# A change to a kernel

A Trainium2 kernel in raw Bass for eight cores. Each change is traced through the code before it is run; then its result is given, and at the end why.

## The inputs

From the reference program:

~~~python
D_MODEL = 1024
BATCH = 8
SEQ = 4096
DEPTH = 1
DA_HEADS = 4
DA_V_DIM = D_MODEL // (2 * DA_HEADS)
DA_HEAD_DIM = DA_V_DIM // 2
A_QK = DA_HEADS * 2 * DA_HEAD_DIM
A_V = DA_HEADS * DA_V_DIM
Q_BLOCK = 128
GLA_HEADS = 4
GLA_DV = D_MODEL // (2 * GLA_HEADS)
GLA_DK = GLA_DV // 2
B_QK = GLA_HEADS * GLA_DK
B_V = GLA_HEADS * GLA_DV
GLA_GATE_RANK = 16
GLA_TAU = 16.0
GLA_CHUNK = 64
RMS_EPS = 1e-6
SPLITS = (A_QK, A_QK, A_V, A_V,
          B_QK, B_QK, B_V, B_V, GLA_GATE_RANK,
          D_MODEL, D_MODEL)
D_IN = sum(SPLITS)
kernel_name = 'hybrid_diffattn_gla_gated_merge'
def setup_inputs(seed: int = 0) -> dict:
    key = jax.random.key(seed)
    ks = jax.random.split(key, 16)
    L = DEPTH
    nrm = jax.random.normal
    f32 = jnp.float32
    return {
        'x': nrm(ks[0], (BATCH, SEQ, D_MODEL), f32),
        'g_pre': 1.0 + 0.05 * nrm(ks[1], (L, D_MODEL), f32),
        'w_in': nrm(ks[2], (L, D_MODEL, D_IN), f32) * D_MODEL ** -0.5,
        'lam_q1': 0.1 * nrm(ks[3], (L, DA_HEAD_DIM), f32),
        'lam_k1': 0.1 * nrm(ks[4], (L, DA_HEAD_DIM), f32),
        'lam_q2': 0.1 * nrm(ks[5], (L, DA_HEAD_DIM), f32),
        'lam_k2': 0.1 * nrm(ks[6], (L, DA_HEAD_DIM), f32),
        'g_sub_a': 1.0 + 0.05 * nrm(ks[7], (L, DA_V_DIM), f32),
        'w_alpha': nrm(ks[8], (L, GLA_GATE_RANK, B_QK), f32) * GLA_GATE_RANK ** -0.5,
        'b_alpha': 0.1 * nrm(ks[9], (L, B_QK), f32),
        'g_sub_b': 1.0 + 0.05 * nrm(ks[10], (L, GLA_DV), f32),
        'w_up_a': nrm(ks[11], (L, A_V, D_MODEL), f32) * A_V ** -0.5,
        'w_up_b': nrm(ks[12], (L, B_V, D_MODEL), f32) * B_V ** -0.5,
        'w_out': nrm(ks[13], (L, D_MODEL, D_MODEL), f32) * D_MODEL ** -0.5,
        'g_post': 1.0 + 0.05 * nrm(ks[14], (L, D_MODEL), f32),
    }
~~~

## The kernel

This version passes the check below. Parts that the changes do not touch are left out, as marked.

~~~python
import math
from contextlib import ExitStack
import numpy as np
import ml_dtypes
import concourse.bass as bass
import concourse.mybir as mybir
from concourse.bass_utils import run_bass_kernel_spmd
F32 = mybir.dt.float32
BF16 = mybir.dt.bfloat16
AF = mybir.ActivationFunctionType
ALU = mybir.AluOpType
AX = mybir.AxisListType
S = 4096
D = 1024
T = 512
NT = S // T
# ... lines 17 to 19 left out
SLOPES = [2.0 ** (-8.0 * (h + 1) / 4) for h in range(4)]
C_QA, C_KA, C_VA, C_ZA, C_QB, C_VB, C_ZB, C_LR, C_GA, C_GB = 0, 512, 1024, 1536, 2048, 2560, 3072, 3584, 3600, 4624
W_QA, W_KA, W_VA, W_ZA, W_QK, W_VB, W_ZB, W_G, W_U, W_O = 0, 1, 2, 3, 4, 5, 6, 7, 11, 13
PLAIN_COL = {W_QA: C_QA, W_KA: C_KA, W_VA: C_VA, W_ZA: C_ZA, W_QK: C_QB, W_VB: C_VB, W_ZB: C_ZB}
# ... lines 24 to 29 stand in the diff
TURN_A = lambda t: 1 <= t < NT - 1
# ... lines 31 to 36 stand in the diff
        self.pool = pool
        self.seq = seq
        self.i = None
        self.users = []
        self.left = 0
# ... lines 42 to 50 stand in the diff
        self.stream = None
        self.work = {}
        self.early_key = None
        self.pools, self.fifo, self.made, self.given, self.base, self.limit = {}, {}, {}, {}, {}, {}
# ... lines 55 to 63 left out
    def at(self, *stream):
        self.stream = stream
    def buf(self, pool):
        self.made[pool] += 1
        return _Buf(pool, self.made[pool] - 1)
    def op(self, alts, fn, reads=(), writes=(), dma=None, nbytes=0, mode=None, atom=None, claim=(), after=(), table=None):
        o = _Op()
        o.alts, o.fn, o.eng = alts, fn, None
        o.is_dma, o.nbytes = dma is not None, nbytes
        o.sem, o.val, o.needs_inc = dma, 0, o.is_dma
        o.idx, o.mode, o.atom, o.table = len(self.ops), mode, atom, table
        o.stream = self.stream
# ... lines 76 to 82 stand in the diff
            if w is not None:
                deps[w.idx] = (w, 0)
        for k in writes:
            for r in self.readers.get(k, ()):
                deps.setdefault(r.idx, (r, 1))
            w = self.last_writer.get(k)
            if w is not None and deps.get(w.idx, (w, 9))[1] != 0:
                deps[w.idx] = (w, 2)
        deps.pop(o.idx, None)
        o.deps = list(deps.values())
        pre = {}
# ... lines 94 to 99 left out
        o.pre = [r for i, r in pre.items() if i not in deps]
# ... lines 101 to 119 left out
    def schedule(self):
        ops = self.ops
        free = dict.fromkeys(ENGS, 0.0)
# ... lines 123 to 144 left out
        def place(pool):
            best, bt = None, 0.0
            late = self.limit[pool] is not None and self.given[pool] >= self.limit[pool]
            for i, b in enumerate(pools[pool][:self.base[pool]] if late else pools[pool]):
                if b is None:
                    return i, 0.0
                if b.left == 0:
                    t = max(u.fin for u in b.users) + SEM_LAT
                    if best is None or t < bt:
                        best, bt = i, t
            return best, bt
        while len(order) < len(ops):
            best = None
            placed = {}
            for e in ENGS:
                ef = free[e]
                for o in avail[e]:
# ... lines 162 to 169 left out
                    for b in o.bufs:
                        if b.i is None:
# ... lines 172 to 177 left out
                            if i is None:
# ... lines 179 to 181 left out
                        else:
                            for u in b.before:
                                if u.fin + SEM_LAT > st:
# ... lines 185 to 193 stand in the diff
            for b in o.bufs:
                if b.i is None:
                    i, _t = place(b.pool)
                    old = pools[b.pool][i]
                    b.before = list(old.users) if old is not None else ()
                    b.i = i
                    pools[b.pool][i] = b
# ... lines 201 to 206 stand in the diff
            occ, tail = o.alts[e]
            if e == "pe" and o.mode != pe_mode:
                st += 0.1
                pe_mode = o.mode
            if e == "act" and o.table is not None and o.table != table:
                st += 1.29
                table = o.table
# ... lines 214 to 220 stand in the diff
            if e == "pe" and o.atom is not None:
                if lock is None:
                    lock, lock_left = o.atom, atoms[o.atom]
# ... lines 224 to 226 left out
            order.append(o)
            for s in o.succ:
                s.nleft -= 1
                if s.nleft == 0:
                    r = 0.0
                    for d, _ in s.deps:
                        if d.eng == "pe" and "pe" in s.alts:
                            t = d.start
                        elif "pe" in s.alts:
                            t = d.fin + 0.11
                        else:
                            t = d.fin + SEM_LAT
                        r = max(r, t)
                    s.ready = r
                    for a in s.alts:
# ... lines 242 to 247 stand in the diff
        for e in ENGS:
            for x in avail[e][:5]:
                print(e, x.idx, [(b.pool, b.seq, b.i) for b in x.bufs])
    def bodies(self, sem_of):
        ops = self.ops
        def waits(o, d, kind):
            if d.is_dma or d.eng != o.eng:
                return True
            return o.eng in ("act", "dve", "pool")
        for o in ops:
# ... lines 258 to 262 left out
        for o in ops:
            if o.is_dma:
                name = o.sem()
                dcnt[name] = dcnt.get(name, 0) + 16
                o.sem, o.val = sem_of(name), dcnt[name]
            elif o.needs_inc:
                cnt[o.eng] += 1
                o.sem, o.val = sem_of(o.eng), cnt[o.eng]
# ... lines 271 to 273 left out
        for n, o in enumerate(ops):
            kn = known[o.eng]
            need = []
            for d in sorted((d for d, kind in o.deps if waits(o, d, kind)), key=lambda d: -at_issue[d.idx][0]):
                if kn.get(id(d.sem), 0) >= d.val:
                    continue
                need.append((d.sem, d.val))
# ... lines 281 to 283 left out
                kn[id(d.sem)] = max(kn.get(id(d.sem), 0), d.val)
            waits_of[o.idx] = need
            at_issue[o.idx] = (n, dict(kn) if o.needs_inc else None)
        def make(eng_name):
            my_ops = [o for o in ops if o.eng == eng_name]
            def body(e):
                for o in my_ops:
                    need = {}
                    for sem, v in waits_of[o.idx]:
                        need[id(sem)] = (sem, max(v, need.get(id(sem), (None, 0))[1]))
# ... lines 294 to 302 left out
def _dve(n, rate=1.0, scalars=0):
    return (0.068 + 0.06 * scalars + n / rate / 960.0, 0.095)
# ... lines 305 to 308 left out
def _build(ntiles=NT):
    nc = bass.Bass("TRN2", target_bir_lowering=False, dynamic_dma_scratch_size=1024)
    def din(name, shape, dt=F32):
        return nc.dram_tensor(name, shape, dt, kind="ExternalInput").ap()
# ... lines 313 to 325 left out
    wsc = nc.dram_tensor("wsc", [NCHUNK, 128, 4096], BF16).ap()
    with ExitStack() as es:
# ... lines 328 to 331 left out
        KT = SB("KT", [128, 4, S], BF16)
        V = SB("V", [128, 4 * NT, 4, 130], BF16)
        NW = 3
        NWX = 2
        vx = V[:, 2 * NT:4 * NT, :, :].rearrange("p g h c -> p (g h c)")
        wbuf = [SB(f"wbuf{i}", [128, 4096], BF16) for i in range(NW)] + [vx[:, i * 4096:(i + 1) * 4096] for i in range(NWX)]
        wlr = SB("wlr", [128, 8, 32], BF16)
        walpha = SB("walpha", [128, 256], BF16)
        xr = [SB(f"xr{i}", [128, 1024], F32) for i in range(2)]
        xa = [SB(f"xa{i}", [128, 1024], F32) for i in range(2)] + xr
        hT = [SB(f"hT{i}", [128, 8, T], BF16) for i in range(2)]
        QT = [SB(f"QT{i}", [128, 4, T], BF16) for i in range(2)]
# ... lines 344 to 374 left out
        eft = SB("eft", [128, 8], F32)
# ... lines 376 to 387 left out
        wlr_st = tmp[1][:, 0:128].rearrange("p (kc c) -> p kc c", kc=8)
        walpha_st = tmp[1][:, 128:384]
        NSTG = 8
        stg = [KT[:, i // 2, 2048 + (i % 2) * 1024:2048 + (i % 2 + 1) * 1024].bitcast(F32) for i in range(NSTG)]
        sqk = SB("sqk", [128, 2, T], BF16)
        block2 = SB("block2", [128, 2, 32], BF16)
        ones = SB("ones", [128, 128], BF16)
        norm = SB("norm", [128, NT + 2], F32)
        okay = SB("okay", [128, 1], BF16)
        flag = SB("flag", [128, 1], mybir.dt.int32)
        qk = PSM("qk", [128, 4, 512], F32)
# ... lines 399 to 406 stand in the diff
            sems = {}
            def sem_of(name):
# ... lines 409 to 420 stand in the diff
                return P.op({"sp": (0.38, 0.0)}, lambda e: e.dma_start(out=fn_out(), in_=src), reads=reads, writes=writes, dma=sem,
                            nbytes=nbytes)
            def copy(out_f, in_f, reads, writes, n, psum=True, bf_in=False, engs=("dve", "act")):
                alts = {}
                if "dve" in engs:
                    alts["dve"] = _dve(n, (2.0 if bf_in else 1.0) if psum else 2.0)
                if "act" in engs:
                    alts["act"] = _act(n, psum)
                if "pool" in engs:
                    alts["pool"] = _pool(n)
                def fn(e):
                    if e is nc.scalar:
                        return e.activation(out=out_f(), in_=in_f(), func=AF.Copy)
                    return e.tensor_copy(out=out_f(), in_=in_f())
# ... lines 435 to 441 stand in the diff
                return P.op(_pe(n), lambda e: e.matmul(out=out_f(), lhsT=lf(), rhs=rf(), start=start, stop=stop, **kw),
                            reads=reads, writes=writes, mode=mode, atom=atom, claim=claim, after=after)
            def transpose(out_f, in_f, reads, writes, after=()):
                return P.op(_pe(128), lambda e: e.transpose(out=out_f(), in_=in_f(), identity=ident[:]), reads=list(reads) + ["ident"],
                            writes=writes, mode="full", after=after)
            consts = ((ident[:], ident_d, "ident", 0), (smalls[:], smalls_d, "smalls", 0),
                      (eft[:], ef_d, "eft", 1), (lamv, lamv_d, "lamv", 1), (tri4[:], tri_d, "tri4", 1),
                      (rmask[:], rmask_d, "rmask", 1), *((walpha_st[32 * j:32 * j + 16, :], w_alpha, f"wast{j}", 1) for j in range(4)),
# ... lines 450 to 462 stand in the diff
            b_lam.i, b_w.i = 0, 1
            P.pools["tmp"][0], P.pools["tmp"][1] = b_lam, b_w
            def small(eng, n, fn, reads, writes):
                return P.op({eng: _pool(n) if eng == "pool" else (_act(n) if eng == "act" else _dve(n))}, fn, reads=reads, writes=writes)
# ... lines 467 to 472 left out
            if near:
# ... lines 474 to 504 left out
            small("dve", 128, lambda e: e.tensor_tensor(out=wlr[:, :, 0:16], in0=wlr_st, in1=smalls[:, 0:8].unsqueeze(2).to_broadcast([128, 8, 16]),
                                                        op=ALU.mult), ["wlrst", "smalls", "wlzero", b_w], ["wlr"])
            def fill(t):
                P.at(t, t + 1, "fill")
            converted = set()
            WB = [-0.2] * 3 + [0.5] * 4 + [1.5] * 8
            def piece(w, k, c, src, rearr, scale, skey):
                b = P.buf("stg")
                P.op({"sp": (0.38, 0.0)}, lambda e: e.dma_start(out=stg[b.i] if rearr is None else stg[b.i].rearrange("p (a c) -> p a c", a=rearr), in_=src),
                     writes=[b], dma=lambda: f"stg{b.i}", nbytes=262144, claim=[w])
                def fn(e):
                    dst = wbuf[w.i][:, k * 512:(k + 1) * 512]
# ... lines 517 to 523 stand in the diff
                    P.op({"sp": (0.38, 0.0)}, lambda e: e.dma_start(out=wbuf[w.i][:, :], in_=wsc[c]), reads=[f"wsc{c}"],
                         writes=[(w, k) for k in range(8)], dma=lambda: f"wld{w.i}", nbytes=1 << 20)
                    return w
                converted.add(c)
                for k in range(8):
                    if c in PLAIN_COL:
                        src = w_in[k * 128:(k + 1) * 128, PLAIN_COL[c]:PLAIN_COL[c] + 512]
                        piece(w, k, c, src, None, (scq if c == W_QA else smalls)[:, k:k + 1], ["scq" if c == W_QA else "smalls"])
                    elif c < W_U:
                        j = c - W_G
                        src = w_in[k * 128:(k + 1) * 128, C_GA:C_GA + 2048].rearrange("p (two c) -> p two c", two=2)[:, :, j * 256:(j + 1) * 256]
                        piece(w, k, c, src, 2, smalls[:, k:k + 1], ["smalls"])
                    elif c < W_O:
                        ab, kc, j = k // 4, k % 4, c - W_U
                        src = w_up[ab][kc * 128:(kc + 1) * 128, j * 512:(j + 1) * 512]
                        piece(w, k, c, src, None, scu[:, ab:ab + 1], [f"scu{ab}"])
                    else:
# ... lines 541 to 551 stand in the diff
                       reads if kc in (0, n - 1) else [], [b] + (list(last) if kc == n - 1 else []), mode=mode, claim=claim if kc == 0 else (),
                       after=after if kc == 0 else ())
            def wk(w):
                return [(w, k) for k in range(8)]
            def fm(w, t, col, b, claim=(), after=(), last=()):
                group(b, 8, wk(w) + [f"hT{t % 2}_{s}" for s in range(4)], lambda kc: wbuf[w.i][:, kc * 512 + col:kc * 512 + col + 128],
                      lambda kc: hT[t % 2][:, kc, :], claim=claim, after=after, last=last)
# ... lines 559 to 571 stand in the diff
                    P.op({"dve": _dve(1)}, lambda e, st=st: e.tensor_scalar(out=statA[st.i][:, 1:2], in0=statA[st.i][:, 0:1], scalar1=1.0 / D, scalar2=EPS,
                                                                           op0=ALU.mult, op1=ALU.add), reads=[st], writes=[(st, 1)])
                    P.op({"pool": (0.45, 0.1)}, lambda e, st=st: e.tensor_tensor(out=statA[st.i][:, 2:3], in0=statA[st.i][:, 1:2], in1=mhalf[:, 0:1], op=ALU.pow),
                         reads=[(st, 1), "mhalf"], writes=[(st, 2)])
                    P.op({"dve": _dve(1024, 2.0, 1)}, lambda e, xb=xb, h=h, st=st: e.tensor_scalar(out=hb[h.i][:, :], in0=xa[xb.i][:], scalar1=statA[st.i][:, 2:3],
                                                                                           scalar2=None, op0=ALU.mult),
                         reads=[xb, (st, 2)], writes=[h])
                    if TURN_X(t):
                        turn(lambda s=s: hT[t % 2][:, :, s * 128:(s + 1) * 128], lambda h=h: hb[h.i][:, :], [h], [f"hT{t % 2}_{s}"],
                             lambda h=h: f"th{h.i}", 262144)
                        continue
                    b = P.buf("pg")
                    for kc in range(8):
                        transpose(lambda kc=kc, b=b: ptr(b)[:, kc, :], lambda kc=kc, h=h: hb[h.i][:, kc * 128:(kc + 1) * 128], [h], [b],
                                  after=[f"hT{t % 2}_{s}"])
                    copy(lambda t=t, s=s: hT[t % 2][:, :, s * 128:(s + 1) * 128], lambda b=b: ptr(b), [b], [f"hT{t % 2}_{s}"], 1024, bf_in=True)
# ... lines 588 to 593 left out
            def b_qa(w, t):
                for j in range(4):
                    b = P.buf("pg")
                    fm(w, t, j * 128, b, after=[f"QT{t % 2}_{j}"])
                    copy(lambda j=j: QT[t % 2][:, j, :], lambda b=b: pg[b.i][:], [b], [f"QT{t % 2}_{j}"], 512)
            def b_ka(w, t):
                for j in range(4):
                    b = P.buf("pg")
                    fm(w, t, j * 128, b)
                    copy(lambda j=j: KT[:, j, t * T:(t + 1) * T], lambda b=b: pg[b.i][:], [b], [f"KT{j}_{t}"] + (["stgdone"] if t == 4 else []), 512)
            def b_va(w, t):
                if t == 4:
                    v_ef(1)
# ... lines 607 to 617 stand in the diff
                                            ("sqk", sqk, KT[:, 0:2, t * T:(t + 1) * T], [f"KT{h}_{t}" for h in range(2)])):
                    keys = ["junk0", "junk1"] if key == "sqq" else ["sqk"]
                    P.op({"dve": _dve(1024, 1.0), "act": _act(1024)}, lambda e, dst=dst, src=src: (
                        e.activation(out=dst[:], in_=src, func=AF.Square) if e is nc.scalar else
                        e.tensor_tensor(out=dst[:], in0=src, in1=src, op=ALU.mult)), reads=deps, writes=keys)
                b = P.buf("pg")
                for j in range(4):
                    P.op({"pe": (0.004 if j else 512 / 2400.0 + 0.1, 0.17)}, lambda e, j=j, b=b: e.matmul(
                        out=pg[b.i][32 * j:32 * j + 32, :], lhsT=block2[:, j // 2, :], rhs=(junk, sqk)[j // 2][:, j % 2, :], start=True, stop=True,
                        tile_position=(0, 32 * j)),
                        reads=["junk0", "junk1", "sqk"] + [f"block2{v}{m}" for v in range(2) for m in range(2)] if j == 0 else
                        (["junk0", "junk1", "sqk"] if j == 3 else []), writes=[b], mode="col32", atom=("norm", t))
                P.op({"dve": _dve(512)}, lambda e, b=b: e.tensor_reduce(out=norm[:, t:t + 1], in_=pg[b.i][:, :], axis=AX.X, op=ALU.max),
                     reads=[b], writes=[f"norm{t}"])
            def decide(t):
                P.at(t, t + 1, "norm")
                small("dve", NT, lambda e: e.tensor_reduce(out=norm[:, NT:NT + 1], in_=norm[:, 0:ntiles], axis=AX.X, op=ALU.max),
                      [f"norm{i}" for i in range(ntiles)], ["normx"])
                small("dve", 1, lambda e: e.tensor_scalar(out=okay[:], in0=norm[:, NT:NT + 1], scalar1=NORM_LIMIT, scalar2=None, op0=ALU.is_le),
                      ["normx"], ["okay"])
                b = P.buf("pg")
                mm(lambda b=b: pg[b.i][:, 0:1], ones[:], okay[:], True, True, 1, ["ones", "okay"], [b])
                small("dve", 1, lambda e, b=b: e.tensor_scalar(out=norm[:, NT + 1:NT + 2], in0=pg[b.i][:, 0:1], scalar1=-1.0, scalar2=128.0,
                                                               op0=ALU.mult, op1=ALU.add), [b], ["short"])
                small("dve", 1, lambda e: e.tensor_copy(out=flag[:], in_=norm[:, NT + 1:NT + 2]), ["short"], ["flag"])
# ... lines 643 to 648 stand in the diff
                        ws.append(acquire(c))
                    f(ws[i], t)
                if near:
                    keep = P.stream
                    norms(t)
                    if t == ntiles - 1:
                        decide(t)
                    P.stream = keep
            def stage_za(t):
                w = acquire(W_ZA)
                for s in range(4):
                    silu(w, t, s, szA, "szA")
            def stage_glaproj(t):
                w = acquire(W_VB)
                for s in range(4):
# ... lines 664 to 670 stand in the diff
                        kc = 4 * r + j
                        P.op({"pe": (0.004 if j else 512 / 2400.0 + 0.0025, 0.17)}, lambda e, r=r, j=j, kc=kc, b=b: e.matmul(
                            out=pg[b.i][32 * j:32 * j + 32, :], lhsT=wlr[:, kc, :], rhs=hT[t % 2][:, kc, :], start=r == 0, stop=r == 1,
                            tile_position=(0, 32 * j)),
                            reads=(["wlr"] + [f"hT{t % 2}_{s}" for s in range(4)]) if kc in (0, 7) else [], writes=[b], mode="col32", atom=("lr", t),
                            after=["lrT"] if kc == 0 else [])
                copy(lambda: lrT[:, :], lambda b=b: pg[b.i][:, :], [b], ["lrT"], 512)
                for c in range(2):
                    b = P.buf("pg")
                    mm(lambda b=b: pg[b.i][:], walpha[:, c * 128:(c + 1) * 128], lrT[:, :], True, True, 512, [f"walpha{j}" for j in range(4)] + ["lrT"], [b], after=[f"gl{c}"])
# ... lines 681 to 694 left out
                w = acquire(W_QK)
                for c in range(2):
                    b = P.buf("pg")
                    fm(w, t, c * 128, b, after=[f"qtT{c}", f"gl{c}"])
                    for hh in range(2):
                        p0 = 64 * hh
                        P.op({"dve": _dve(512)}, lambda e, c=c, hh=hh, b=b, p0=p0: e.scalar_tensor_tensor(
                            out=qtT[p0:p0 + 64, c, hh, :], in0=pg[b.i][p0:p0 + 64, :], scalar=0.125, in1=gl[p0:p0 + 64, c, :], op0=ALU.mult,
                            op1=ALU.mult), reads=[b, f"gl{c}"], writes=[f"qtT{c}"])
                for c in range(2):
                    b = P.buf("pg")
# ... lines 706 to 712 stand in the diff
                b = None if TURN_K(t) else P.buf("pg")
                for s in range(0 if TURN_K(t) else 4):
                    for c in range(2):
                        transpose(lambda s=s, c=c, b=b: ptr(b)[:, s * 2 + c, :], lambda s=s, c=c: ktT[:, c, s * 128:(s + 1) * 128],
                                  ["ktT0", "ktT1"], [b], after=["khat0", "khat1"])
                if not TURN_K(t):
                    copy(lambda: khat[:].rearrange("p s c k -> p (s c) k"), lambda b=b: ptr(b), [b], ["khat0", "khat1"], 1024, bf_in=True)
                fill(t)
                w = acquire(W_ZB)
                for s in range(4):
                    silu(w, t, s, szB, "szB")
            def gb_home(t):
                if t == ntiles - 1 and ntiles > 1:
                    return QT[(t + 1) % 2], "gbL", [f"QT{(t + 1) % 2}_{h}" for h in range(4)]
# ... lines 727 to 733 stand in the diff
                    for c in range(2):
                        mm(lambda c=c, bA=bA: pg[bA.i][:, c * 256:(c + 1) * 256], ktT[:, c, sl], qtT[:, c, :, sl], True, True, 256,
                           [f"ktT{c}", f"qtT{c}"], [bA], after=["ATs"])
                    P.op({"dve": _dve(512)}, lambda e, bA=bA: e.tensor_tensor(out=ATs[:], in0=pg[bA.i][:], in1=tri4[:], op=ALU.mult), reads=[bA, "tri4"],
                         writes=["ATs"])
                    bS = P.buf("pg")
                    for c in range(2):
                        mm(lambda c=c, bS=bS: pg[bS.i][:, c * 256:(c + 1) * 256], khat[:, s, c, :], vb[:, s, c * 256:(c + 1) * 256], True, True, 256,
                           [f"khat{c}", f"vb{s}"], [bS], after=["ste0", "ste1"])
                    bO = P.buf("pg")
# ... lines 744 to 783 left out
            def stage_att(t):
# ... lines 785 to 829 left out
                def pv_pair(p):
# ... lines 831 to 834 left out
                    for a in range(2):
                        for kbi, av, off in got:
# ... lines 837 to 839 left out
                            for m in range(2):
                                first = (h, u, a) not in begun
# ... lines 842 to 890 left out
            def gates(t, j, wg):
                for ab in range(2):
                    b = P.buf("pg")
                    ap, keys, claim = tanh_home(t, j, ab)
# ... lines 895 to 899 left out
            def ups(t, j, wu):
                gbh, gbk, _ = gb_home(t)
# ... lines 902 to 913 left out
                for ab, (src, name) in enumerate(((gaT, "gaT"), (gbh, gbk))):
                    b = P.buf("pg")
                    off = ab * 2048 + (j % 4) * 128
                    ap, keys = zs[ab]
                    group(b, 4, [(wu, ab * 4 + kc) for kc in range(4)] + [f"{name}{a}" for a in range(4)],
                          lambda kc, off=off, w=wu: wbuf[w.i][:, off + kc * 512:off + kc * 512 + 128], lambda kc, src=src: src[:, kc, :], after=keys)
# ... lines 920 to 944 left out
            def stage_f(t):
# ... lines 946 to 954 left out
                for s in range(4):
# ... lines 956 to 962 left out
                    for hh in range(2):
                        b, z = P.buf("pg"), P.buf("tmp")
                        zs.append(z)
                        group(b, 8, [f"yT{kc}" for kc in range(8)] + [wo[i][1][2 * k + hh] for i in range(2) for k in range(4)],
                              lambda kc, s=s: yT[:, kc, s * 128:(s + 1) * 128],
                              lambda kc, hh=hh: (wo[kc // 4][0]() if callable(wo[kc // 4][0]) else wo[kc // 4][0])[
# ... lines 969 to 974 left out
                    P.op({"dve": _dve(1)}, lambda e, st=st: e.tensor_tensor(out=statF[st.i][:, 2:3], in0=statF[st.i][:, 0:1], in1=statF[st.i][:, 1:2], op=ALU.add),
                         reads=[(st, 0), (st, 1)], writes=[(st, 2)])
                    P.op({"dve": _dve(1)}, lambda e, st=st: e.tensor_scalar(out=statF[st.i][:, 3:4], in0=statF[st.i][:, 2:3], scalar1=1.0 / D, scalar2=EPS,
                                                                           op0=ALU.mult, op1=ALU.add), reads=[(st, 2)], writes=[(st, 3)])
                    P.op({"pool": (0.45, 0.1)}, lambda e, st=st: e.tensor_tensor(out=statF[st.i][:, 4:5], in0=statF[st.i][:, 3:4], in1=mhalf[:, 0:1], op=ALU.pow),
                         reads=[(st, 3), "mhalf"], writes=[(st, 4)])
                    for hh in range(2):
                        P.op({"dve": _dve(512, 1.0, 1)}, lambda e, hh=hh, xt=xt, st=st, z=zs[hh]: e.scalar_tensor_tensor(
                            out=xt()[:, hh * 512:(hh + 1) * 512], in0=tmp[z.i][:], scalar=statF[st.i][:, 4:5], in1=xt()[:, hh * 512:(hh + 1) * 512],
                            op0=ALU.mult, op1=ALU.add), reads=[zs[hh], (st, 4), xb], writes=[(xb, hh)])
                    P.op({"sp": (0.38, 0.0)}, lambda e, xt=xt, g=g: e.dma_start(out=out[g * 128:(g + 1) * 128, :], in_=xt()[:]),
# ... lines 986 to 1000 stand in the diff
                    P.close("w")
                    P.early_key = None
                if t == ntiles - 1 and ntiles == NT:
                    stage_za(t)
                    stage_glaproj(t)
# ... lines 1006 to 1009 left out
                    P.at(t + 0.4, t + 0.85, "late")
                    wg = None
                    for j in range(4):
                        if j % 2 == 0:
                            wg = acquire(W_G + j // 2)
                        gates(t, j, wg)
# ... lines 1016 to 1026 stand in the diff
                    stage_a(t + 1)
                    fill(t)
# ... lines 1029 to 1036 stand in the diff
        block = es.enter_context(nc.Block())
        def run(name):
            def body(e):
                quick[name](e)
                far = e.value_load(flag[0:1, 0:1])
                with e.If(far != 0):
                    e.drain()
                    e.sem_inc(gate, 1)
                    e.wait_ge(gate, len(ENGS))
# ... lines 1046 to 1095 left out
~~~

## The check

Each version is built for the chip and then run in the instruction-level simulator with its race detector on. The run must end, and the outputs must be finite and agree with the reference within bounds. A version can fail by a data race, a semaphore race, a deadlock, NaN or inf, wrong values, a read of memory that it has not written, or a refusal by the build. The simulator fills memory that was never written with NaN and refuses most reads of bytes that still belong to an earlier tile.

## Change 1, to the kernel above

~~~diff
--- before.py
+++ after.py
@@ -24,6 +24,7 @@
 NCHUNK = 15
 EXP_SHIFT = 20.0
 NORM_LIMIT = 134.0
+ROUNDS = 4
 TURN_X = lambda t: t >= 2
 TURN_K = lambda t: t >= 1
 TURN_B = lambda t: t >= 1
@@ -31,6 +32,7 @@
 REACH = [int((104.0 + 2 * 137.0 / 8 + 127 * s) / (128 * s)) for s in SLOPES]
 ENGS = ("pe", "act", "dve", "pool", "sp")
 SEM_LAT = 0.15
+DMA_US = {1 << 20: 2.8, 1 << 19: 1.55, 1 << 18: 0.9}
 class _Buf:
     __slots__ = ("pool", "seq", "i", "users", "left", "before")
     def __init__(self, pool, seq):
@@ -42,9 +44,10 @@
         self.before = ()
 class _Op:
     __slots__ = ("eng", "alts", "fn", "deps", "bufs", "is_dma", "sem", "val", "needs_inc", "prio", "idx", "mode", "atom", "table",
-                 "stream", "pre", "nleft", "succ", "start", "fin", "ready", "nbytes")
+                 "stream", "pre", "nleft", "succ", "start", "fin", "ready", "nbytes", "due", "heirs")
 class _Prog:
-    def __init__(self):
+    def __init__(self, due=None):
+        self.due = due
         self.ops = []
         self.last_writer = {}
         self.readers = {}
@@ -76,7 +79,8 @@
         o.prio = self.work.get(o.stream, 0.0)
         if "pe" in alts:
             self.work[o.stream] = o.prio + alts["pe"][0]
-        o.succ, o.start, o.fin, o.ready = [], 0.0, 0.0, 0.0
+        o.succ, o.start, o.fin, o.ready, o.heirs = [], 0.0, 0.0, 0.0, []
+        o.due = None if self.due is None else self.due[o.idx]
         deps = {}
         for k in reads:
             w = self.last_writer.get(k)
@@ -185,9 +189,9 @@
                                     st = u.fin + SEM_LAT
                     if not ok:
                         continue
-                    key = (st, o.prio, o.idx)
+                    key = (st, o.prio if e == "pe" or o.due is None else o.due, o.idx)
                     if best is None or key < best[:3]:
-                        best = (st, o.prio, o.idx, o, e)
+                        best = (*key, o, e)
             if best is None: self.report(avail)
             assert best is not None, ("stuck", len(order), [(e, [x.idx for x in avail[e]][:5]) for e in ENGS])
             st, _, _, o, e = best
@@ -201,6 +205,8 @@
                     self.given[b.pool] += 1
                 if b.before:
                     o.deps.extend((u, 1) for u in b.before)
+                    for u in b.before:
+                        u.heirs.append(o)
                 b.left -= 1
             for a in o.alts:
                 avail[a].remove(o)
@@ -214,7 +220,7 @@
             o.eng, o.start = e, st
             free[e] = st + occ
             if o.is_dma:
-                dma_free = max(dma_free, free[e]) + o.nbytes / 300e3
+                dma_free = max(dma_free, free[e]) + DMA_US.get(o.nbytes, o.nbytes / 290e3)
                 o.fin = dma_free + 1.8
             else:
                 o.fin = free[e] + tail
@@ -242,6 +248,17 @@
                         avail[a].append(s)
         self.ops = order
         self.span = max(o.fin for o in order)
+    def needs(self):
+        due = {}
+        end = self.span
+        for o in reversed(self.ops):
+            d = end
+            for s in o.succ + o.heirs:
+                lag = 0.11 if "pe" in s.alts else SEM_LAT
+                d = min(d, (s.start if s.eng == "pe" else due[s.idx]) - lag)
+            occ, tail = o.alts[o.eng]
+            due[o.idx] = d - (o.fin - o.start)
+        return due
     def report(self, avail):
         for nm, bs in self.pools.items():
             print(nm, [(b.seq, b.left, b.users[0].idx) if b else None for b in bs], "given", self.given[nm])
@@ -399,8 +416,8 @@
         acc = [PSM(f"acc{i}", [128, 512], F32) for i in range(2)]
         NPG = 2
         pg = [PSM(f"pg{i}", [128, 512], F32) for i in range(NPG)]
-        def program(tag, near):
-            P = _Prog()
+        def program(tag, near, due=None, dry=False):
+            P = _Prog(due)
             for nm, n in (("pg", NPG), ("w", NW), ("xa", 2), ("xr", 2), ("hb", 2), ("tmp", NTMP), ("PT", NPT), ("oaf", NO), ("otmp", 2),
                           ("statA", NST), ("statF", NST), ("statB", NST), ("statE", NST), ("stg", NSTG), ("gatedB", 2)):
                 P.pool(nm, n, nm not in ("pg", "tmp"), {"w": NWX, "xa": 2, "hb": 4}.get(nm, 0))
@@ -409,12 +426,13 @@
                 if name not in sems:
                     sems[name] = es.enter_context(nc.semaphore(f"s{tag}_{name}"))
                 return sems[name]
-            for nm in ENGS:
-                sem_of(nm)
-            for nm in (["cst0", "cst1", "cst2"] + [f"stg{i}" for i in range(NSTG)] + [f"wld{i}" for i in range(NW + NWX)] + [f"wst{i}" for i in range(NW + NWX)]
-                       + [f"xa{i}" for i in range(4)] + [f"xr{i}" for i in range(2)] + [f"sxr{i}" for i in range(2)] + [f"sxa{i}" for i in range(2)] + ["ko0", "ko1"]
-                       + [f"th{i}" for i in range(6)] + ["tk0", "tk1", "tb0", "tb1"] + [f"ta{i}" for i in range(4)]):
-                sem_of(nm)
+            if not dry:
+                for nm in ENGS:
+                    sem_of(nm)
+                for nm in ([f"cst{i}" for i in range(12)] + [f"stg{i}" for i in range(NSTG)] + [f"wld{i}" for i in range(NW + NWX)] + [f"wst{i}" for i in range(NW + NWX)]
+                           + [f"xa{i}" for i in range(4)] + [f"xr{i}" for i in range(2)] + [f"sxr{i}" for i in range(2)] + [f"sxa{i}" for i in range(2)] + ["ko0", "ko1"]
+                           + [f"th{i}" for i in range(6)] + ["tk0", "tk1", "tb0", "tb1"] + [f"ta{i}" for i in range(4)]):
+                    sem_of(nm)
             def ptr(b):
                 return pg[b.i][:, :].bitcast(BF16).rearrange("p (n c) -> p n c", c=128)
             def load(fn_out, src, sem, writes, nbytes, reads=()):
@@ -435,7 +453,7 @@
                 return P.op(alts, fn, reads=reads, writes=writes)
             def turn(out_f, in_f, reads, writes, sem, nbytes):
                 return P.op({"sp": (0.6, 0.0)}, lambda e: e.dma_start_transpose(out=out_f(), in_=in_f()), reads=reads, writes=writes, dma=sem,
-                            nbytes=2 * nbytes)
+                            nbytes=2 * nbytes - 1)
             def mm(out_f, lhsT, rhs, start, stop, n, reads, writes, mode="full", atom=None, claim=(), after=(), **kw):
                 lf = lhsT if callable(lhsT) else (lambda: lhsT)
                 rf = rhs if callable(rhs) else (lambda: rhs)
@@ -450,13 +468,9 @@
                       (wlr_st, w_in[:, C_LR:C_LR + 16].rearrange("(kc p) c -> p kc c", p=128), "wlrst", 1), (gpost[:], gpost_d, "gpost", 2))
             for n in range(3):
                 P.at((-3, -0.95, -0.3)[n], 0)
-                keys = []
-                for dst, src, key, m in consts:
+                for i, (dst, src, key, m) in enumerate(consts):
                     if m == n:
-                        load(lambda dst=dst: dst, src, lambda n=n: f"cst{n}", [key], 60000)
-                        keys.append(key)
-                for k in keys:
-                    P.last_writer[k] = P.ops[-1]
+                        load(lambda dst=dst: dst, src, lambda i=i: f"cst{i}", [key], 60000)
             P.at(-0.95, 0)
             setup = {"lamv": P.buf("tmp"), "w": P.buf("tmp")}
             b_lam, b_w = setup["lamv"], setup["w"]
@@ -517,7 +531,7 @@
                     if e is nc.scalar:
                         return e.activation(out=dst, in_=stg[b.i], func=AF.Copy, scale=scale)
                     return e.tensor_scalar(out=dst, in0=stg[b.i], scalar1=scale, scalar2=None, op0=ALU.mult)
-                P.op({"dve": _dve(512, 2.0, 1), "act": (0.6, 0.115), "pool": (1.2, 0.05)}, fn, reads=[b, "stgdone"] + skey, writes=[(w, k)])
+                P.op({"dve": _dve(512, 2.0, 1), "act": (0.6, 0.115), "pool": (1.7, 0.05)}, fn, reads=[b, "stgdone"] + skey, writes=[(w, k)])
             def acquire(c):
                 w = P.buf("w")
                 if c in converted:
@@ -541,11 +555,17 @@
                         kc, hh = (c - W_O) * 4 + k // 2, k % 2
                         src = w_out[kc * 128:(kc + 1) * 128, hh * 512:(hh + 1) * 512]
                         piece(w, k, c, src, None, 0.5, [])
+                if c <= W_VA:
+                    held.append((c, w))
+                else:
+                    store(c, w)
+                return w
+            held = []
+            def store(c, w, gate=()):
                 keep, P.stream = P.stream, (WB[c], WB[c] + 1)
-                P.op({"sp": (0.38, 0.0)}, lambda e: e.dma_start(out=wsc[c], in_=wbuf[w.i][:, :]), reads=[(w, k) for k in range(8)],
+                P.op({"sp": (0.38, 0.0)}, lambda e: e.dma_start(out=wsc[c], in_=wbuf[w.i][:, :]), reads=[(w, k) for k in range(8)] + list(gate),
                      writes=[f"wsc{c}"], dma=lambda: f"wst{w.i}", nbytes=1 << 20)
                 P.stream = keep
-                return w
             def group(b, n, reads, lhs, rhs, count=512, claim=(), after=(), out_f=None, last=(), mode="full"):
                 for kc in range(n):
                     mm(out_f or (lambda: pg[b.i][:, :]), lambda kc=kc: lhs(kc), lambda kc=kc: rhs(kc), kc == 0, kc == n - 1, count,
@@ -559,13 +579,13 @@
             def tm(w, t, s, b, claim=(), after=()):
                 group(b, 8, wk(w) + [f"hT{t % 2}_{s}"], lambda kc: hT[t % 2][:, kc, s * 128:(s + 1) * 128],
                       lambda kc: wbuf[w.i][:, kc * 512:(kc + 1) * 512], claim=claim, after=after)
-            def stage_a(t):
+            def stage_a(t, gate=()):
                 P.at(t - 0.6, t - 0.15, "a") if t > 1 else P.at((-2, -0.5)[t], (-1, -0.3)[t], "a")
                 for s in range(4):
                     g = 4 * t + s
                     xb, h, st = P.buf("xa"), P.buf("hb"), P.buf("statA")
                     load(lambda xb=xb: xa[xb.i][:], x[g * 128:(g + 1) * 128, :], lambda xb=xb: f"xa{xb.i}", [xb], 524288,
-                         reads=[f"gates{t - 2}"] if t >= 2 else [])
+                         reads=[f"gates{t - 2}"] if t >= 2 else list(gate))
                     P.op({"act": (1.04, 0.02)}, lambda e, xb=xb, h=h, st=st: e.activation(out=hb[h.i][:, :], in_=xa[xb.i][:], func=AF.Square,
                                                                                                accum_out=statA[st.i][:, 0:1]),
                          reads=[xb], writes=[h, st])
@@ -607,11 +627,12 @@
                 for s in range(4):
                     b = P.buf("pg")
                     tm(w, t, s, b)
-                    g = 4 * t + s
-                    P.op({"dve": _dve(512)}, lambda e, g=g, b=b: e.tensor_tensor(
-                        out=V[:, g, :, 0:128], in0=pg[b.i][:].rearrange("p (h c) -> p h c", h=4),
-                        in1=eft[:, (g % 2) * 4:(g % 2) * 4 + 4].unsqueeze(2).to_broadcast([128, 4, 128]), op=ALU.mult),
-                        reads=[b, "eft", f"Vef{g // (2 * NT)}{g % 2}"], writes=[f"V{g}"])
+                    v_out(4 * t + s, lambda b=b: pg[b.i][:], b)
+            def v_out(g, src, key):
+                P.op({"dve": _dve(512)}, lambda e: e.tensor_tensor(
+                    out=V[:, g, :, 0:128], in0=src().rearrange("p (h c) -> p h c", h=4),
+                    in1=eft[:, (g % 2) * 4:(g % 2) * 4 + 4].unsqueeze(2).to_broadcast([128, 4, 128]), op=ALU.mult),
+                    reads=[key, "eft", f"Vef{g // (2 * NT)}{g % 2}"], writes=[f"V{g}"])
             def norms(t):
                 P.at(t, t + 1, "norm")
                 for key, dst, src, deps in (("sqq", junk, QT[t % 2][:, 0:2, :], [f"QT{t % 2}_{h}" for h in range(2)]),
@@ -643,6 +664,34 @@
                 P.op({"sp": (0.05, 0.0)}, lambda e: None, reads=["flag"], writes=["flagsp"])
                 for en in ("pe", "act", "dve", "pool"):
                     P.op({en: (0.05, 0.0)}, lambda e: None, reads=["flag"], writes=[f"flag{en}"])
+            def opening(ws):
+                for i, c in enumerate((W_QA, W_KA, W_VA)):
+                    w = acquire(c)
+                    ws.append(w)
+                    if i == 1:
+                        pgs = [P.buf("pg") for _ in range(2)]
+                        homes = [(lambda a=a: acc[a][:, :], f"acc{a}") for a in range(2)] + [(lambda b=b: pg[b.i][:, :], b) for b in pgs]
+                    else:
+                        homes = [(lambda j=j: qk[:, j, :], f"qk{j // 2}") for j in range(4)]
+                    for kc in range(8):
+                        for j in range(4):
+                            if i < 2:
+                                lhs, rhs = (lambda w=w, kc=kc, j=j: wbuf[w.i][:, kc * 512 + j * 128:kc * 512 + (j + 1) * 128]), (lambda kc=kc: hT[0][:, kc, :])
+                            else:
+                                lhs, rhs = (lambda kc=kc, j=j: hT[0][:, kc, j * 128:(j + 1) * 128]), (lambda w=w, kc=kc: wbuf[w.i][:, kc * 512:(kc + 1) * 512])
+                            mm(homes[j][0], lhs, rhs, kc == 0, kc == 7, 512, [(w, kc)] + ([f"hT0_{s}" for s in range(4)] if kc == 0 else []), [homes[j][1]])
+                    for j in range(4):
+                        src, key = homes[j]
+                        if i == 0:
+                            copy(lambda j=j: QT[0][:, j, :], src, [key], [f"QT0_{j}"], 512)
+                        elif i == 1:
+                            copy(lambda j=j: KT[:, j, 0:T], src, [key], [f"KT{j}_0"], 512)
+                        else:
+                            v_out(j, src, key)
+                if near:
+                    keep = P.stream
+                    norms(0)
+                    P.stream = keep
             def stage_batt(t, ws):
                 for i, (c, f) in enumerate(((W_QA, b_qa), (W_KA, b_ka), (W_VA, b_va))):
                     if i == len(ws):
@@ -664,7 +713,7 @@
                     b = P.buf("pg")
                     tm(w, t, s, b, after=[f"vb{s}"])
                     copy(lambda s=s: vb[:, s, :], lambda b=b: pg[b.i][:], [b], [f"vb{s}"], 512)
-                P.at(*((t + 0.15, t + 0.3) if t == ntiles - 1 else (t + 0.5, t + 0.7)), "g")
+                P.at(*{ntiles - 1: (t + 0.15, t + 0.3), 1: (t + 0.05, t + 0.15)}.get(t, (t + 0.5, t + 0.7)), "g")
                 b = P.buf("pg")
                 for r in range(2):
                     for j in range(4):
@@ -706,7 +755,7 @@
                     fm(w, t, 256 + c * 128, b, after=[f"ktT{c}", f"cum{c}"])
                     P.op({"dve": _dve(512)}, lambda e, c=c, b=b: e.tensor_tensor(out=ktT[:, c, :], in0=pg[b.i][:], in1=cum[:, c, :], op=ALU.mult),
                          reads=[b, f"cum{c}"], writes=[f"ktT{c}"])
-                P.at(*((t + 0.3, t + 0.35) if t == ntiles - 1 else (t + 0.7, t + 0.75)), "k")
+                P.at(*{ntiles - 1: (t + 0.3, t + 0.35), 1: (t + 0.2, t + 0.25)}.get(t, (t + 0.7, t + 0.75)), "k")
                 if TURN_K(t):
                     for c in range(2):
                         turn(lambda c=c: khat[:, :, c, :], lambda c=c: ktT[:, c, :], [f"ktT{c}"], [f"khat{c}"], lambda c=c: f"tk{c}", 131072)
@@ -727,7 +776,7 @@
                 return gbT, "gbT", []
             def stage_gla(t):
                 gbh, gbk, gbw = gb_home(t)
-                P.at(*((t + 0.35, t + 0.8) if t == ntiles - 1 else (t + 0.75, t + 1)), "c")
+                P.at(*{ntiles - 1: (t + 0.35, t + 0.8), 0: (t + 0.75, t + 1.2)}.get(t, (t + 0.75, t + 1)), "c")
                 for s in range(4):
                     sl = slice(s * 128, (s + 1) * 128)
                     bA = P.buf("pg")
@@ -986,15 +1035,16 @@
                          reads=[xb, (xb, 0), (xb, 1)], writes=[f"out{g}"], dma=lambda xb=xb, kind=kind: f"s{kind}{xb.i}", nbytes=524288)
             P.early_key = True
             stage_a(0)
-            if ntiles > 1:
-                stage_a(1)
+            ws = []
+            P.at(-1, -0.5, "b")
+            opening(ws)
+            stage_a(1, [(ws[1], 7)])
             P.close("xa")
             P.close("hb")
-            ws = []
-            for t in (0, 1):
-                if t < ntiles:
-                    P.at((-1, -0.3)[t], (-0.4, 0)[t], "b")
-                    stage_batt(t, ws)
+            for c, w in held:
+                store(c, w, ["hT1_3"])
+            P.at(-0.3, 0, "b")
+            stage_batt(1, ws)
             for t in range(ntiles + 1):
                 fill(t)
                 if t == 2:
@@ -1016,11 +1066,14 @@
                     continue
                 if t < ntiles:
                     stage_za(t)
+                if t == 1:
+                    stage_glaproj(t)
                 if t > 0:
                     stage_e(t - 1, 4 if t == ntiles == NT else 0)
                     stage_f(t - 1)
                 if t < ntiles:
-                    stage_glaproj(t)
+                    if t != 1:
+                        stage_glaproj(t)
                     stage_gla(t)
                     stage_att(t)
                 if 1 <= t and t + 1 < ntiles:
@@ -1029,8 +1082,14 @@
                     stage_batt(t + 1, [])
             P.op({"sp": (0.05, 0.0)}, lambda e: None, reads=[f"out{g}" for g in range(4 * ntiles)] + [f"wsc{c}" for c in range(NCHUNK)], writes=["end"])
             P.schedule()
-            return P, P.bodies(sem_of)
-        first, quick = program("n", True)
+            return P, None if dry else P.bodies(sem_of)
+        due, shortest = None, None
+        for _ in range(ROUNDS):
+            trial, _none = program("n", True, due, True)
+            if shortest is None or trial.span < shortest[0]:
+                shortest = trial.span, due
+            due = trial.needs()
+        first, quick = program("n", True, shortest[1])
         rest, full = program("f", False)
         _build.span, _build.full_span = first.span, rest.span
         gate = es.enter_context(nc.semaphore("s_gate"))
~~~

### Trace

1. Hunks, in order.
 - `ROUNDS = 4` and `DMA_US`: constants of the planner's model.
 - `_Op` gains `due` and `heirs`; `_Prog` takes `due`.
 - `schedule`: the tie-break off the PE becomes `o.due`; each user in `b.before` records its heirs; the modelled DMA time changes.
 - `needs()`: a backward pass giving a latest time per op.
 - `program(tag, near, due, dry)`: a dry build makes no semaphores; `cst0..2` become `cst0..11`.
 - `turn`: `2 * nbytes - 1`; constants: one semaphore each, and the loop rewriting `P.last_writer` goes; pool cost 1.7.
 - `acquire`: stores of chunks 0..2 are held, and `store` takes a gate; `stage_a` takes a gate.
 - `v_out` is split from `b_va`; `opening` is new and uses `qk`, `acc0/1` and two `pg` slots.
 - Streams move for tile 1's glaproj and tile 0's gla.
 - Driver: `opening`, then `stage_a(1, ...)`, held stores, `stage_batt(1, ws)`; glaproj(1) now precedes e(0) and f(0).
 - Three or more dry trials choose `due`.

2. Planner. `due[o.idx]` is read with `o.idx = len(self.ops)` at creation, and `needs` stores by the same `idx`. Is every `due[s.idx]` present when it is read? `self.ops` is the placed order. A successor or heir is placed after `o`, so the reversed walk meets it first. `s.eng` is set for all. `best = (*key, o, e)` still unpacks as five fields, and `best[:3]` is the key. `due` contains a value for each op, as the program is rebuilt by the same calls.

3. Can a new order create a runtime deadlock? The engines' bodies are slices of one `order`, in which each op enters after its dependencies and after the previous users of its slot (`b.left == 0`). Every wait thus points backward in one total order, so no cycle can form. A planner with no placeable op would hit `assert best is not None`; that remains a build risk, taken up in step 7.

4. Dry builds. `sem_of` is reached eagerly only under `if not dry`, and otherwise from `bodies`, which a dry build skips. DMA names are lambdas not called until then. Live semaphores per program: 5 + 12 + 8 + 5 + 5 + 4 + 2 + 2 + 2 + 2 + 6 + 2 + 2 + 4 = 61. Two programs plus `gate` make 123, under the 256 the Trainium skill gives.

5. Constants. Order: ident 0, smalls 1, eft 2, lamv 3, tri4 4, rmask 5, wast 6 to 9, wlrst 10, gpost 11. That is twelve names for `range(12)`. The removed block pointed every key of a group at its last load because they shared one semaphore and only the full count is meaningful. Now each key has its own DMA and semaphore with value 16, which matches the skill's rule that only the full 16 means all data landed. Could a consumer have leaned on a neighbour's key? The printed `wlr` op lists `wlrst`, `smalls` and `b_w`; fused pieces list `smalls`, `scq`; `v_out` lists `eft`. Some other consumers are left out.

6. `opening`, PSUM. Chunk 0 writes `qk[:, 0..3]`, four banks, keys `qk0, qk0, qk1, qk1`. Chunk 1 writes acc0, acc1 and two pg banks. Chunk 2 writes the `qk` banks again. All banks: 4 + 2 + 2 = 8. Each of the four groups owns a bank, so a `start` at kc = 0 clears no other group's bits. Chunk 2, kc = 0, j = 0 writes `qk0`, whose readers are the copies of j = 0 and j = 1, so it waits for both. Copy j = 0 reads `qk0`, last written by kc = 7, j = 1, after its own group's last matmul; PE matmuls complete in program order per the skill. Is the hidden attention code using the same names `qk0/qk1` and `acc0/acc1`? Those lines are left out; no printed line contradicts them.

7. `opening`, slots. Can two pg buffers starve? Tile 0's transposes use pg but finish before `hT0_*`, which kc = 0 reads. Tile 1's x loads read `(ws[1], 7)`, so its transposes come later. A slot taken by another group is returned after its copy; `group` claims a slot at kc = 0, when all of `wk(w)` is already due. Opening's later matmuls need `(w, kc)` from pieces, and pieces use only `stg` and `w` slots. No hold-and-wait on pg appears.

8. `opening`, SBUF reads. `(w, kc)` is read by every matmul, so each waits for its conversion and counts as a user of `w`. hT0 is listed only at kc = 0. Are kc = 1..7 safe as reads after writes? Each follows kc = 0 of its bank through the write chain on `homes[j][1]`, on the in-order PE. As reads before the overwrite? hT[0] is next written by stage_a(2)'s `turn`, which waits for the listed readers, among them tile 0's za, glaproj and gates matmuls. Their x load also reads `gates0`.

9. Does any schedule put those listed readers before opening's last matmul? Gates(0) uses the first W_G buffer, which comes after eleven earlier acquires (QA, KA, VA, ZA, VB, QK, ZB, then ZA, VB, QK, ZB for tile 1). With at most five slots in the `w` pool, seven must already be released, and reloads need `wsc` stores. The pool is created FIFO by `nm not in ("pg", "tmp")`, and the three opening buffers are the first granted. Opening's PE stream at -1 to -0.5 is also the lowest but tile 0's own. The overlap window would need the PE to skip opening for a whole tile; attention 0 itself needs QT0, KT0 and V0.

10. Copies out. `QT0_{j}`, `KT{j}_0`, `V{0..3}` are the same keys as `b_qa`, `b_ka`, `b_va` write. `v_out` reads PSUM fp32 and eft in SBUF, one PSUM tensor input, legal. Bounds: `KT[:, j, 0:512]`, wbuf columns up to 7·512 + 512 = 4096.

11. Held stores. `held` is bound before any call. Each store reads all `(w, k)` and `hT1_3`, so a slot is held until its store ends; `hT1_3` needs x, hb and pg, not a fresh `w` slot. `wst{w.i}` differs by slot, and a slot passes on only after its users finish. Stores are recorded before the first reload at `stage_batt(2)`, so `wsc0..2` have their writer.

12. `stage_batt(1, ws)`: `len(ws)` is 3, `i == len(ws)` never holds, so tile 1 uses the same three buffers. `norms(0)` is called in `opening`, norms(1) here, and decide stays at the last tile.

13. glaproj(1) before e(0). Program order decides dependencies: does e(0) read or borrow anything glaproj(1) overwrites? Printed: ups reads gaT and gbT, and glaproj writes neither. `tanh_home`'s buffers are left out. The last tile already records za and glaproj ahead of what follows, so e(6) must come after glaproj(7) there, in left-out lines. That suggests the homes avoid vb, qtT, ktT, khat and szB, without proving it.

14. gla(0) now shares time with glaproj(1), streams to 1.2. Does a glaproj matmul hold pg while waiting on gla(0)? Each group carries `after=` for its destination (`vb{s}`, `qtT{c}`, `ktT{c}`, `lrT`, `gl{c}`, `szB{s}`) on its first matmul, so `schedule` places that matmul, and gives it a bank, only behind the earlier readers of that destination. The khat turn waits for its readers on SP and holds no bank.

15. Weighing. No fault follows from printed lines. The riskiest new access is opening's use of `qk` and `acc` outside the pg pool, closed by the keys in `homes` provided the hidden attention shares them; next is glaproj(1) ahead of e(0), supported by the last tile's order. The expected result is a pass; wrong values from a borrowed home or a race on an unmatched key are the remaining possibilities.

Verdict before the run: it passes the check (chance of passing: 77 in 100).

### Result

The version passed the check.

## Why change 1 passed

A near version read memory that it had not written, or went out of bounds:

~~~text
RuntimeError: Attempt to read data for sbuf tensor sb_ident (id: 60) accessed memory that's uninitialized
~~~

From that version to this one:

~~~diff
--- before.py
+++ after.py
@@ -430,5 +430,5 @@
                 for nm in ENGS:
                     sem_of(nm)
-                for nm in (["cst0", "cst1", "cst2"] + [f"stg{i}" for i in range(NSTG)] + [f"wld{i}" for i in range(NW + NWX)] + [f"wst{i}" for i in range(NW + NWX)]
+                for nm in ([f"cst{i}" for i in range(12)] + [f"stg{i}" for i in range(NSTG)] + [f"wld{i}" for i in range(NW + NWX)] + [f"wst{i}" for i in range(NW + NWX)]
                            + [f"xa{i}" for i in range(4)] + [f"xr{i}" for i in range(2)] + [f"sxr{i}" for i in range(2)] + [f"sxa{i}" for i in range(2)] + ["ko0", "ko1"]
                            + [f"th{i}" for i in range(6)] + ["tk0", "tk1", "tb0", "tb1"] + [f"ta{i}" for i in range(4)]):
@@ -469,11 +469,7 @@
             for n in range(3):
                 P.at((-3, -0.95, -0.3)[n], 0)
-                keys = []
-                for dst, src, key, m in consts:
+                for i, (dst, src, key, m) in enumerate(consts):
                     if m == n:
-                        load(lambda dst=dst: dst, src, lambda n=n: f"cst{n}", [key], 60000)
-                        keys.append(key)
-                for k in keys:
-                    P.last_writer[k] = P.ops[-1]
+                        load(lambda dst=dst: dst, src, lambda i=i: f"cst{i}", [key], 60000)
             P.at(-0.95, 0)
             setup = {"lamv": P.buf("tmp"), "w": P.buf("tmp")}
~~~

The place most likely to break was the constants. `needs()` dates each op from `o.succ + o.heirs`, and off the PE `schedule` now breaks ties of modelled start time by `o.due`.

In the near version `P.last_writer[k] = P.ops[-1]` pointed `ident` and `smalls` at the `smalls` load. The `ident` load then had no successor, its due time fell near the end of the span, and `smalls` could be issued first. `bodies` counts a shared semaphore in scheduled order, so on `cst0` the `smalls` load would hold 16 and `ident` 32. A consumer of `ident` waits for 16 and never for its own load. The message, an uninitialized read of `sb_ident`, fits; the reader, likely a `transpose`, is not named.

In the starting kernel equal `o.prio` fell back to `o.idx`, so `ident` went first and the last load's 32 covered both.

Here each load keeps its own key and its own `cst{i}`. Consumers depend on the load that writes their bytes, and that load inherits their deadline. The deciding rule comes from the code: a cumulative wait on the last recorded load covers its group only while that load is also the last of the group to be issued. The Trainium skill adds that DMA completion is not FIFO per issuing engine.

On a chip. No chip run of this version is shown, and a pass in the simulator leaves that open.

The trace in hindsight. Step 5 decided it: one DMA, one semaphore, value 16 per constant. It did not connect this with step 2's new tie-break, which is what made the shared count unsafe.

Step 7 is false where it says "No hold-and-wait on pg appears": chunk 1 takes both pg slots at kc = 0 and holds them while kc = 1 to 7 wait for their pieces. This is harmless because pieces take `stg` and `w` slots, not pg.

Steps 6, 13 and 14 rested on left-out lines: attention's PSUM keys, `tanh_home`, the order around e(6), and how `after=` gates a bank. The pass settles those doubts for the simulated schedule. The recount of 61 semaphores per program, 123 in all, holds.

To carry over. When a scheduler's tie-break changes, check every wait that stands for several DMAs through the last recorded one on a shared semaphore: it covers the others only if they are still issued before it.
